# A change to a kernel

A Trainium2 kernel in raw Bass. Each change is traced through the code before it is run; then its result is given, and at the end why.

## The inputs

From the reference program:

~~~python
D_MODEL = 1024
BATCH = 1
SEQ = 256
DEPTH = 2
CONV_CH = D_MODEL // 2
CONV_WIDTH = 31
SB_HEADS = 8
SB_HEAD_DIM = 64
SB_WIDTH = SB_HEADS * SB_HEAD_DIM
Q_BLOCK = 128
EV_IN = 2 * CONV_CH + 3 * SB_WIDTH
EV_OUT_IN = CONV_CH + SB_WIDTH
LRU_WIDTH = D_MODEL
LRU_BLOCKS = 8
LRU_BLOCK_SIZE = LRU_WIDTH // LRU_BLOCKS
LRU_CONV_WIDTH = 4
LRU_C = 8.0
N_GROUPS = 4
EXPERTS_PER_GROUP = 4
N_EXPERTS = N_GROUPS * EXPERTS_PER_GROUP
TOP_K = 2
GROUP_SCORE_K = 2
D_FF_EXPERT = 512
MOE_BLOCK = 128
N_EVEN = (DEPTH + 1) // 2
N_ODD = DEPTH // 2
EPS = 1e-6
GRID_W = 64
CTX_LEN = 256
HEAD_DIM = 64
BLOCK = 128
WINDOW = 128
A_HEADS = 4
A_KV_HEADS = 2
B_HEADS = 4
B_KV_HEADS = 2
C_HEADS = 8
C_Q_RANK = 256
C_KV_RANK = 128
C_NOPE_DIM = 64
C_ROPE_DIM = 32
C_V_DIM = 64
D_MIX = (A_HEADS + B_HEADS) * HEAD_DIM + C_HEADS * C_V_DIM
D_FF = 4 * D_MODEL
ROPE_THETA = 10000.0
NORM_EPS = 1e-6
NEG_INF = -1e30
DEEPNORM_ALPHA = (2 * DEPTH) ** 0.25
DEEPNORM_BETA = (8 * DEPTH) ** -0.25
def setup_inputs(seed=0):
    out = dict(first_inputs(seed))
    for name, value in second_inputs(seed + 1).items():
        if name != "x":
            out[name + "_2"] = value
    return out
def setup_inputs(seed=0):
    import zlib
    import numpy as np
    out = dict(_drawn_inputs(seed))
    spreads = {}
    factors = {'ev_dw_b': 3.266,
     'ev_ln_g': 3.429,
     'ev_ln_b': 5.492,
     'ev_q_g': 2.865,
     'ev_k_g': 4.342,
     'od_conv_b': 2.675,
     'od_rg_b': 8.0,
     'od_ig_b': 4.665,
     'ctx_2': 6.501,
     'c_ctx_2': 2.748,
     'b_mod_2': 7.107,
     'sink_a_2': 64.0,
     'q_norm_b_2': 8.0,
     'k_norm_b_2': 8.0,
     'mla_q_norm_2': 8.0,
     'mla_kv_norm_2': 8.0,
     'w_uq_2': 5.377,
     'w_uk_2': 5.838}
    for name, (base, spread) in spreads.items():
        noise = np.random.default_rng([zlib.crc32(name.encode()), seed]).standard_normal(out[name].shape)
        drawn = base * np.exp(spread * noise) if base else spread * noise
        out[name] = __import__('jax').numpy.asarray(drawn.astype(out[name].dtype))
    for name, factor in factors.items():
        out[name] = (out[name] * factor).astype(out[name].dtype)
    return out
~~~

## The kernel

This version passes the check below. Parts that the changes do not touch are left out, as marked.

~~~python
import math
from contextlib import ExitStack
import numpy as np
import concourse.bass as bass
from concourse import mybir
P = 128
CW = 2048
NSLOT = 8
NCHUNK = 24 * 4 + 14 + 13 + 2 * 96 + 2 * 44
CAP = 128
EPS = 1e-6
ALPHA = 4.0 ** 0.25
# ... lines 13 to 80 left out
class Tok:
    def __init__(self, sem, val):
        self.sem, self.val = sem, val
class Queue:
    def __init__(self, sem):
        self.sem, self.n, self.q, self.last, self.pending = sem, 0, [], None, []
    def __call__(self, fn, *after, sig=True):
        self.q.append((self.pending + list(after), fn, sig))
        self.pending = []
        if sig:
            self.n += 1
            self.last = Tok(self.sem, self.n)
# ... lines 93 to 96 left out
    def run(self, eng, items, seen):
        def wait(after):
# ... lines 99 to 106 left out
        for item in items:
            if isinstance(item, Load):
                wait([item.after])
                if self.regs is None:
                    self.regs = [eng.alloc_register(f"n{i}_{self.sem.name}") for i in range(4)]
# ... lines 112 to 117 left out
            else:
                after, fn, sig = item
                wait(after)
# ... lines 121 to 123 left out
class Load:
    def __init__(self, ap, after):
        self.ap, self.after = ap, after
class Above:
    def __init__(self, limit, items, n):
        self.limit, self.items, self.n = limit, items, n
class Slot:
    def __init__(self, t):
        self.t, self.free = t, []
class Turn:
    def __init__(self, slots):
        self.slots, self.i = slots, -1
    def take(self):
        self.i = (self.i + 1) % len(self.slots)
        return self.slots[self.i]
def build(nc, d):
    F32 = mybir.dt.float32
    ALU = mybir.AluOpType
    ACT = mybir.ActivationFunctionType
    AX = mybir.AxisListType
    MUL, ADD, MAX, MIN, SUB = ALU.mult, ALU.add, ALU.max, ALU.min, ALU.subtract
# ... lines 145 to 151 stand in the diff
        with ExitStack() as first:
            HHt, work, *ring = [first.enter_context(nc.sbuf_tensor(n, [P, w], F32)) for n, w in big]
        halves = {n: ctx.enter_context(nc.sbuf_tensor(n + "_halves", [P, w], R)) for n, w in big}
        XXt = sb("XX", 8 * 512)
        par = sb("par", NPAR)
        con = sb("con", NCON)
        modt = [sb(f"modt{i}", 96) for i in range(2)]
        cnt = ctx.enter_context(nc.sbuf_tensor("cnt", [P, 16], mybir.dt.int32))
        m1t = sb("m1t", 32)
        condt = sb("condt", 24)
        small = sb("small", 256)
        bank = [ctx.enter_context(nc.psum_tensor(f"bank{i}", [P, 512], F32)) for i in range(8)]
        slot_sem = [ctx.enter_context(nc.semaphore(f"s_slot{i}")) for i in range(NSLOT)]
# ... lines 165 to 168 left out
        T = Queue(ctx.enter_context(nc.semaphore("s_pe")))
        V = Queue(ctx.enter_context(nc.semaphore("s_dve")))
        A = Queue(ctx.enter_context(nc.semaphore("s_act")))
        G = Queue(ctx.enter_context(nc.semaphore("s_pool")))
        XX = XXt[:, :].rearrange("p (k n) -> p k n", k=8)
        HH = HHt[:, :].rearrange("p (k n) -> p k n", k=8)
        def par_(name, i=0, n=1, rows=slice(0, P)):
            o, w = POFF[name]
            return par[rows, o + i:o + i + n]
        def con_(name, rows=slice(0, P), a=0, b=None):
            o, w = COFF[name]
            return con[rows, o + a:o + (w if b is None else b)]
        def tt(E, out, a, b, op, *after):
            return E(lambda e: e.tensor_tensor(out, a, b, op), *after)
        def ts(E, out, a, s1, s2, op0, op1, *after):
            if s2 is None:
                return E(lambda e: e.tensor_scalar(out, a, s1, None, op0), *after)
            return E(lambda e: e.tensor_scalar(out, a, s1, s2, op0, op1), *after)
        def stt(out, a, s, b, op0, op1, *after):
            return V(lambda e: e.scalar_tensor_tensor(out=out, in0=a, scalar=s, in1=b, op0=op0, op1=op1), *after)
        def cp(E, out, a, *after):
            return E(lambda e: e.tensor_copy(out, a), *after)
        def act(out, a, f, *after, scale=1.0, bias=0.0, accum=None):
            if accum is None:
                return A(lambda e: e.activation(out, a, f, bias=bias, scale=scale), *after)
            return A(lambda e: e.activation(out, a, f, bias=bias, scale=scale, accum_out=accum), *after)
        def mm(out, l, r, start, stop, *after, sig=False, skip=False):
            return T(lambda e: e.matmul(out, l, r, start=start, stop=stop, skip_group_check=skip), *after, sig=sig)
        def mms(out, pairs, *after):
            for i, (l, r) in enumerate(pairs):
                t = mm(out, l, r, i == 0, i == len(pairs) - 1, *(after if i == 0 else ()), sig=i == len(pairs) - 1)
            return t
        def tp(out, a, *after, sig=False):
            n = a.shape[0]
            return T(lambda e: e.transpose(out, a, con_("ident", slice(0, n), 0, n)), *after, sig=sig)
        def vrecip(out, a, *after):
            return V(lambda e: e.reciprocal(out, a), *after)
        def join():
            qs = (T, V, A, G)
            ends = [q.last for q in qs]
            for q in qs:
                q.pending = [t for t in ends if t is not None]
        def bc(ap, n):
            return ap.unsqueeze(1).broadcast_to([ap.shape[0], n, ap.shape[1]])
        class Chunk:
            def __init__(self, i):
                self.slot, self.released = i % NSLOT, None
                self.ready = Tok(slot_sem[self.slot], 16 * (i // NSLOT + 1))
                self.t = ring[self.slot][:, :]
            def view(self, k):
                return self.t.rearrange("p (k n) -> p k n", k=k)
        def r_(ap):
            return halves[ap.tensor.name][:, ap.offset:ap.offset + ap.shape[1]]
        def split(hi, lo, src, E, *after):
            th = act(r_(hi), src, ACT.Copy, *after)
            return [th, tt(E, r_(lo), src, r_(hi).bitcast(F32), SUB, th)]
        class Halves:
            def __init__(self, hi, lo, c):
                self.hi, self.lo, self.free = hi, lo, []
                if c is not None:
                    self.h, self.l = self.cut(c)
            def cut(self, c):
                return [r_(a).rearrange("p (k c) -> p k c", c=c) for a in (self.hi, self.lo)]
        def mm3(out, l, r, start, stop, *after, sig=False):
            mm(out, l[0], r[0], start, False, *after)
# ... lines 234 to 242 stand in the diff
                if not self.keys:
                    return
                ck, s = chunk(*self.keys.pop(0)), self.bufs.take()
                h = Halves(s.t, ck.t, self.c)
                self.n += 1
                h.t = split(s.t, ck.t, ck.t, G if self.pool and self.n % 3 == 0 else V, ck.ready, s.free)
                h.ck, h.s = ck, s
                self.q.append(h)
            def take(self):
                return self.q.pop(0)
            def done(self, h, t):
                h.ck.released, h.s.free = t, [t]
                self.feed()
        chunks = []
        def chunk(*key):
            plan.append(key)
            chunks.append(Chunk(len(chunks)))
            return chunks[-1]
        def above(limit, body):
            qs = (T, V, A)
# ... lines 263 to 267 left out
            for q, (items, n) in zip(qs, held):
                items.append(Above(limit, q.q, q.n - n))
                q.last = Tok(q.sem, q.n)
                q.q = items
        banks = Turn([Slot(b) for b in bank])
        class Modulation:
            def __init__(self, which, l, conds, parts, bias, out, acc, banks):
                n = len(conds)
                self.acc, self.banks = [Slot(a) for a in acc], banks
                self.mod = modt[out][:, 0:48 * n].rearrange("p (j n) -> p j n", n=n)
                self.ends = []
                self.gen = self.parts(which, l, conds, parts, bias)
            def step(self, n=1):
                for _ in range(n):
                    next(self.gen, None)
# ... lines 283 to 329 left out
        def rms_mod(x, gname, mod, s0, t_mod, t_x, bg=None):
# ... lines 331 to 336 left out
            if bg is not None:
                bg.step(11)
                t_mod = list(bg.ends)
            ta = stt(m1t[:, 0:8], mod[:, s0 + 8:s0 + 16, 0], 1.0, par_(gname, 0, 8), ADD, MUL, t_mod)
            ends = []
# ... lines 342 to 347 left out
        def moe(l, mod, t_h, which, ml, conds, parts, bias, out):
            w = [MW]
            def wk(n):
                w[0] += n
                return work[:, w[0] - n:w[0]]
# ... lines 353 to 362 left out
            def rank_below(out, v, n, lim, t):
# ... lines 364 to 367 left out
                tb = tt(V, x2, a, b, ALU.is_equal, t)
                tb = tt(V, x2, x2, lt.unsqueeze(1).broadcast_to([P, n, 4, 4]), MUL, tb)
                tb = tt(V, x1, x1, x2, ADD, ta, tb)
                tb = V(lambda e: e.tensor_reduce(out, x1, AX.X, ADD), tb)
# ... lines 372 to 394 left out
            rows = work[:, 0:2048].rearrange("p (a n) -> p a n", a=2)
# ... lines 396 to 411 left out
            PT = [Slot(wk(256)) for _ in range(2)]
# ... lines 413 to 434 left out
            def gather(p, x, tp_, whole=False):
                ends = []
# ... lines 437 to 469 left out
            def up(e):
                x = xg[e % 2]
                bt = [bs.take(), bs.take()]
# ... lines 473 to 485 left out
            def down(e):
                ends = []
# ... lines 488 to 500 left out
            def beyond(t):
# ... lines 502 to 506 left out
                def load():
                    i = len(loads)
                    if i < len(keys):
                        s, sem, at = bufs[i % 2], s_more[2 * l + i % 2], plan.index(keys[i][1])
                        A(lambda e: e.dma_start(s.t, d["ws"][at]).then_inc(sem, 16), s.free, sig=False)
# ... lines 512 to 570 left out
        def even(t_h, bg):
            w = [MW]
            def wk(n):
                w[0] += n
                return work[:, w[0] - n:w[0]]
# ... lines 576 to 626 left out
            gq = small[:, 0:1]
            t_gq = ts(V, gq, par_("evq"), 0.125, None, MUL, None, t_in)
            t_qk = {}
            sq = [sqw[:, 0:2, :], sqw[:, 2:4, :]]
            rs = [sqw[:, 4:6, :], sqw[:, 6:8, :]]
            use = [[], []]
            for n, (dst, gain) in enumerate(((qT, gq), (kT, par_("evk")))):
                for j in range(2):
# ... lines 635 to 641 left out
                    pv = b.t[:, :].rearrange("p (m n) -> p m n", m=2)
                    ta = act(sq[i], pv, ACT.Square, t, use[i])
                    b2 = bs.take()
# ... lines 645 to 678 left out
            st = con_("strict")
# ... lines 680 to 743 left out
            t_o = []
# ... lines 745 to 747 left out
        def project_out(name, src, mod, t_src):
            ends = []
# ... lines 750 to 763 left out
        def odd(mod, t_h):
            w = [MW]
            def wk(n):
                w[0] += n
                return work[:, w[0] - n:w[0]]
# ... lines 769 to 773 left out
            th = wk(2048).rearrange("p (c n) -> p c n", c=8)
# ... lines 775 to 793 left out
            t_x, t_y, ys = {}, [], []
            def half(j):
# ... lines 796 to 801 left out
                pv = b.t[:, :].rearrange("p (m n) -> p m n", m=2)
# ... lines 803 to 820 left out
            for n in range(8):
                b = bs.take()
                mms(b.t[:, 0:256], [(vw[:, n, :], xc[:, n, :])], ck.ready, b.free, t_x[n])
                t = mms(b.t[:, 256:512], [(vw[:, 8 + n, :], xc[:, n, :])])
                t_r.append(act(rr[:, n, :], b.t[:, 0:256], ACT.Sigmoid, t, bias=par_("rgb", n)))
                t_i.append(act(ii[:, n, :], b.t[:, 256:512], ACT.Sigmoid, t, bias=par_("igb", n)))
                b.free = [t_i[-1]]
            ck.released = t
            for j in range(4):
                half(j)
            t_ix = tt(V, ii, ii, xc, MUL, t_i, [t_x[n] for n in range(8)])
            t_a = []
            for n in range(8):
                ta = act(th[:, n, :], rr[:, n, :], ACT.Tanh, t_r[n], t_ls, scale=ls8[:, n:n + 1])
                t_a.append(act(rr[:, n, :], rr[:, n, :], ACT.Exp, ta, scale=ls8[:, n:n + 1]))
            t = tt(V, sqw, rr, rr, MUL, t_a)
            f = lambda ap: ap.rearrange("p c n -> p (c n)")
            t = stt(f(th), f(sqw), 1.0, f(th), ADD, MUL, t)
            t = act(th, th, ACT.Sqrt, t, scale=-1.0)
            t_y = [act(o_, pv, ACT.Gelu_apprx_tanh, ty) for o_, pv, ty in ys]
            t = tt(V, ii, ii, th, MUL, t, t_ix)
            ends = []
            for n in range(8):
# ... lines 844 to 850 stand in the diff
                w[0] += n
                return work[:, w[0] - n:w[0]]
            def wt_(k, n):
                return wk(k * n).rearrange("p (k n) -> p k n", k=k)
            NQ = 256 if last else 512
            qA, qB = wt_(2, 512), wt_(2, 512)
            kA, kB = wk(512), wk(512)
# ... lines 858 to 890 stand in the diff
                b2.free = [ta]
# ... lines 892 to 982 stand in the diff
            for h in range(8):
                b = bs.take()
                t = mms(b.t[0:96, 0:NQ], [(wv[:, k, 96 * h:96 * h + 96], cq[:, k, 0:NQ]) for k in range(2)], ck.ready, b.free, t_cq)
# ... lines 986 to 1004 stand in the diff
                b = bs.take()
                t = mms(b.t[0:64, :], [(ck.t[:, 64 * h:64 * h + 64], ckv)], ck.ready, b.free, t_ckv)
                if h % 2:
                    tk_c.append(cp(V, kC[0:64, h, :], b.t[0:64, :], t))
# ... lines 1009 to 1014 stand in the diff
                tv_c.append(act(vC[:, i, :], b.t[:, :], ACT.Copy, t))
                b.free = [tv_c[-1]]
            ck.released = t_ukv = t
            O = HH
            free = [f for s in bs.slots for f in s.free]
            sb_ = Turn([Slot(bank[i]) for i in range(3)])
            tb_ = Turn([Slot(bank[i]) for i in (3, 4)])
# ... lines 1022 to 1034 stand in the diff
                    for r in range(2):
                        units.append((q, c, r))
            N = len(units)
            SM, PT = {}, {}
            cur = [None]
            t_o = []
            for i in range(N + 3):
                if i < N:
                    q, c, r = units[i]
                    h = 2 * c + r
                    k0, nk = (0, 4) if q < 2 else (256, 2)
                    n = 128 * nk
                    qs, ks = slice(128 * q, 128 * q + 128), slice(k0, k0 + n)
                    if h < 8:
                        g = h % 4
                        rows = slice(64 * (g // 2), 64 * (g // 2) + 64)
                        lq, lk = (qA, kA) if h < 4 else (qB, kB)
                        lq, lk = lq[rows, g % 2, qs], lk[rows, ks]
                        dep = (tq_a, tk_a) if h < 4 else (tq_b, tk_b)
# ... lines 1054 to 1061 left out
                    if h < 4:
                        s = sc_.take()
                        fr = s.free
                        if q < 2:
# ... lines 1066 to 1068 left out
                            tb = cp(V, s.t[:, z0:z0 + 128], b.t[:, z0:z0 + 128], t, fr)
                            tc = act(s.t[:, 256:512], b.t[:, 256:512], ACT.Copy, ta, tb, fr)
                            td = [ta, tb, tc]
                        else:
                            td = [cp(V, s.t[:, 0:n], b.t[:, 0:n], t, fr)]
# ... lines 1074 to 1099 left out
                if i >= 3:
# ... lines 1101 to 1107 left out
                    o = cur[0]
                    if h < 4:
                        vv = lambda kt: vA[:, kt, 64 * (h // 2):64 * (h // 2) + 64]
                        dv = tv_a
                    elif h < 8:
                        vv = lambda kt: vB[:, kt, 64 * ((h - 4) // 2):64 * ((h - 4) // 2) + 64]
                        dv = tv_b
                    else:
                        vv = lambda kt: vC[:, kt, 64 * (h - 8):64 * (h - 8) + 64]
                        dv = tv_c
                    tl = mms(o.t[64 * r:64 * r + 64, 0:128], [(vv(kt0 + j), x.t[:, P * j:P * j + P]) for j in range(nk)], t, dv, o.free)
                    x.free = [tl]
                    if r == 1:
# ... lines 1121 to 1127 stand in the diff
            def add(self, o_, t, lag=2):
                if o_ is not None:
                    self.q.append((o_, t))
                while len(self.q) > lag:
                    o_, t = self.q.pop(0)
                    self.t = mm(self.b.t[:, 0:self.n], con_("ones"), XX[:, o_, 0:self.n], self.i == 0, self.i == 7, t, self.b.free, sig=self.i == 7)
                    self.i += 1
            def end(self):
                self.add(None, None, 0)
                return self.t
        def ln_res(n, sums, b2):
            tmp = work[:, 0:4096].rearrange("p (k n) -> p k n", k=8)
            mu = work[:, 4096:4608]
            rs = work[:, 4608:5120]
            t = sums.end()
            t = ts(V, mu[:, 0:n], sums.b.t[:, 0:n], 1.0 / 1024, None, MUL, None, t)
            sums.b.free = [t]
            tq = []
            tm = []
# ... lines 1147 to 1155 left out
        def gated(dst, src, mod, j, n, ends, t, tmp_slot):
            s = tmp_slot.take()
            ta = []
            for q in range(n // 256):
                c = slice(256 * q, 256 * q + 256)
                ta.append(act(s.t[:, c], src[:, c], ACT.Copy, t, s.free, scale=mod[:, j, q:q + 1]))
            tv = stt(dst[:, 0:n], dst[:, 0:n], ALPHA, s.t[:, 0:n], MUL, ADD, ta)
            s.free = [tv]
            ends.append(tv)
            return ta
        def layer2(l, t_x, mod, t_mod, bg):
            last = l == 1
            n = 256 if last else 512
            nq = n // 256
            ga, ba = small[:, 128:136], small[:, 136:144]
            gh, bh = [small[:, 144 + 16 * i:160 + 16 * i].rearrange("p (k n) -> p k n", n=2)[:, :, 0:nq] for i in range(2)]
            each = lambda name: par_(f"{name}{l}", 0, 8).unsqueeze(2).broadcast_to([P, 8, nq])
            t_g = [ts(V, ga, par_(f"l1g{l}", 0, 8), ALPHA, None, MUL, None, t_in), ts(V, ba, par_(f"l1b{l}", 0, 8), ALPHA, None, MUL, None, t_in)]
            t = ts(V, gh, mod[:, 32:40, 0:nq], 1.0, None, ADD, None, t_mod)
# ... lines 1175 to 1200 stand in the diff
                off[0] += m
                return work[:, off[0] - m:off[0]]
            Hh = area(4096)
            Fs = [Halves(area(2048), area(2048), 512) for _ in range(2)]
            rl = Turn([Slot(area(512)) for _ in range(2)])
            assert off[0] <= WORK - 5 * CW
            X = Halves(Hh, HHt[:, :], 512)
            t_h, t_a = [], []
            for k in range(8):
                tv = tt(V, XX[:, k, 0:n], XX[:, k, 0:n], rs[:, 0:n], MUL, t)
                th = []
                for q in range(nq):
                    c = slice(256 * q, 256 * q + 256)
                    th.append(ts(V, HH[:, k, c], XX[:, k, c], gh[:, k, q:q + 1], bh[:, k, q:q + 1], MUL, ADD, tv, t_g))
                c = slice(512 * k, 512 * k + n)
                t_h.append(split(Hh[:, c], HHt[:, c], HHt[:, c], G, th))
                t_a.append(act(XX[:, k, 0:n], XX[:, k, 0:n], ACT.Identity, th, scale=ga[:, k:k + 1], bias=ba[:, k:k + 1]))
            sums = Sums(sums.b, n)
            def fc1(f):
                F = Fs[f % 2]
                F.t = []
                for j in range(2):
                    w_ = st.take()
# ... lines 1224 to 1239 left out
            def fc2(f):
                F = Fs[f % 2]
                for j in range(2):
                    w_ = st.take()
# ... lines 1244 to 1262 left out
            ends = []
# ... lines 1264 to 1270 left out
        mod = bg.mod
        t_h = rms_mod(X1, "mixg0", mod, 0, None, t_in, bg)
        join()
        t_o = even(t_h, bg)
        t_mod = bg.end()[1]
        join()
        t_x = project_out("evout", O1, mod, t_o)
        t_h = rms_mod(X1, "ffng0", mod, 24, t_mod, t_x)
        join()
        t_x, (mod, t_mod) = moe(0, mod, t_h, "mod", 1, cond1, [3], "mod_b1", 1)
        join()
        t_h = rms_mod(X1, "mixg1", mod, 0, t_mod, t_x)
        join()
        t_o = odd(mod, t_h)
        join()
        t_x = project_out("odout", O1, mod, t_o)
        t_h = rms_mod(X1, "ffng1", mod, 24, t_mod, t_x)
        join()
        t_x, (mod, t_mod) = moe(1, mod, t_h, "mod2", 0, cond2, [3, 3], "b_mod0", 0)
# ... lines 1290 to 1292 left out
        t_x = layer2(0, [t_x, t_ctx], mod, t_mod, bg)
        mod, t_mod = bg.end()
        t_x = layer2(1, t_x, mod, t_mod, bg)
# ... lines 1296 to 1298 left out
        def _(sp):
            for dst, src in loads:
                sp.dma_start(dst, src).then_inc(s_in, 16)
            for i, ck in enumerate(chunks):
                if i == ctx_at:
                    sp.wait_ge(ctx_after.sem, ctx_after.val)
                    sp.dma_start(XX[:, :, 256:512], d["cT"]).then_inc(s_ctx, 16)
# ... lines 1306 to 1308 left out
                sp.dma_start(ck.t, d["ws"][i]).then_inc(slot_sem[ck.slot], 16)
            for t in t_x:
                sp.wait_ge(t.sem, t.val)
            sp.dma_start(d["out"], XX[:, :, 0:256]).then_inc(s_out, 16)
            sp.wait_ge(s_out, 16)
        @block.tensor
        def _(pe):
            T.emit(pe)
        @block.vector
        def _(dve):
            V.emit(dve)
        @block.scalar
        def _(a):
            A.emit(a)
        @block.gpsimd
        def _(pool):
            G.emit(pool)
    return plan
def lay_out(x, plan):
    f = lambda a: np.asarray(a)
    def cols(a):
# ... lines 1330 to 1334 left out
    X = {k: f(v) for k, v in x.items()}
    def one(key):
        n = key[0]
        if n in ("mod", "mod2"):
            w = X["mod_w" if n == "mod" else "w_mod_2"][key[1]]
            _, l, k, g = key
            return w[P * k:P * k + P, CW * g:CW * g + CW]
        if n == "evin":
            return tiles(X["ev_in_w"][0], 256 * key[1], 256 * key[1] + 256)
        if n == "evout":
            return tiles(X["ev_out_w"][0], 256 * key[1], 256 * key[1] + 256)
        if n == "odin":
            return tiles(X["od_in_w"][0], 256 * key[1], 256 * key[1] + 256)
        if n == "odout":
            return tiles(X["od_out_w"][0], 256 * key[1], 256 * key[1] + 256)
        if n in ("w1", "w3"):
            return tiles(X["ex_" + n][key[1], key[2]][512 * key[3]:512 * key[3] + 512], 0, 512)
        if n == "w2":
            return tiles(X["ex_w2"][key[1], key[2]], 512 * key[3], 512 * key[3] + 512)
        if n == "rgig":
# ... lines 1355 to 1360 stand in the diff
        if n == "uq":
            return tiles(X["w_uq_2"][key[1]], 0, 768)
        if n == "ukv":
            return np.concatenate([X["w_uk_2"][key[1]], X["w_uv_2"][key[1]]], 1)
        if n == "wout":
            return tiles(X["w_out_2"][key[1]], 256 * key[2], 256 * key[2] + 256)
        if n == "fc1":
            c = 512 * key[2] + 256 * key[3]
            return tiles(X["w_fc1_2"][key[1]], c, c + 256)
        if n == "fc2":
            _, l, h, o = key
            return tiles(X["w_fc2_2"][l][512 * h:512 * h + 512], 512 * o, 512 * o + 512)
# ... lines 1373 to 1383 stand in the diff
        par[:, o:o + w] = a
    put("c", cols(X["c"]))
    put("c2", cols(X["c_2"]))
    put("cc2", cols(X["c_ctx_2"]))
    put("dww", X["ev_dw_w"][0].reshape(31, 4, P).transpose(2, 1, 0).reshape(P, 124))
    put("dwb", cols(X["ev_dw_b"]))
    put("lng", cols(X["ev_ln_g"]))
    put("lnb", cols(X["ev_ln_b"]))
    twice = lambda a: np.concatenate([a, a]).reshape(P, 1)
    put("evq", twice(X["ev_q_g"][0]))
    put("evk", twice(X["ev_k_g"][0]))
    put("odw", X["od_conv_w"][0].reshape(4, 8, P).transpose(2, 1, 0).reshape(P, 32))
    put("odb", cols(X["od_conv_b"]))
    put("rgb", cols(X["od_rg_b"]))
    put("igb", cols(X["od_ig_b"]))
    put("lam", cols(X["od_lam"]))
    put("rb", np.broadcast_to(X["router_b"], (P, 16)))
    put("rw", X["router_w"].reshape(8, P, 16).transpose(1, 0, 2).reshape(P, 128))
    for l in range(2):
        put(f"mod_b{l}", cols(X["mod_b"][l]))
# ... lines 1404 to 1432 left out
~~~

## The check

Each version is built for the chip and then run in the instruction-level simulator with its race detector on. The run must end, and the outputs must be finite and agree with the reference within bounds. A version can fail by a data race, a semaphore race, a deadlock, NaN or inf, wrong values, a read of memory that it has not written, or a refusal by the build. The simulator fills memory that was never written with NaN and refuses most reads of bytes that still belong to an earlier tile.

## Change 1, to the kernel above

~~~diff
--- before.py
+++ after.py
@@ -145,7 +145,7 @@
     plan = []
     with ExitStack() as ctx:
         R = mybir.dt.float32r
-        WORK = 24576
+        WORK = 24640
         big = [("HH", 8 * 512), ("work", WORK)] + [(f"ring{i}", CW) for i in range(NSLOT)]
         def sb(name, n):
             return ctx.enter_context(nc.sbuf_tensor(name, [P, n], F32))
@@ -234,9 +234,11 @@
             mm(out, l[0], r[1], False, False)
             return mm(out, l[1], r[0], False, stop, sig=sig)
         class Stream:
-            def __init__(self, keys, bufs, c, pool=False):
+            def __init__(self, keys, bufs, c, pool=False, after=()):
                 self.keys, self.bufs, self.c, self.pool = list(keys), Turn([Slot(b) for b in bufs]), c, pool
                 self.q, self.n = [], 0
+                for s in self.bufs.slots:
+                    s.free = list(after)
                 for _ in range(len(bufs) - 1):
                     self.feed()
             def feed(self):
@@ -844,7 +846,7 @@
                 tv = V(lambda e, n=n: e.tensor_tensor_scan(xc[:, n, :], rr[:, n, :], ii[:, n, :], 0.0, MUL, ADD), t)
                 ends.append(tt(V, O1[:, n, :], xc[:, n, :], yb[:, n, :], MUL, tv, t_y))
             return ends
-        def mix2(l, mod, t_mod, t_x):
+        def mix2(l, mod, t_mod, t_x, fc_keys):
             last = l == 1
             w = [0]
             def wk(n):
@@ -858,33 +860,57 @@
             vA, vB = wt_(4, 128), wt_(4, 128)
             qC, kC = wt_(8, 512), wt_(8, 512)
             vC = wt_(4, 512)
+            base = w[0]
             cq, ckv, kr = wt_(2, 512), wk(512), wk(512)
-            sq, t1, t2_ = wk(1024), wk(512), wk(512)
+            scr = Turn([Slot((wk(1024), wk(512), wk(512))) for _ in range(3)])
+            X = Halves(work[:, 6144 - 2048:6144 + 2048], HHt[:, :], 512)
+            ws = Stream([("win", l, j) for j in (4, 5, 0, 1, 2, 3)], [work[:, 8192 + CW * i:8192 + CW * i + CW] for i in range(3)], 256)
             s1 = m1t[:, 0:16].rearrange("p (k n) -> p k n", n=2)
             t = ts(V, s1, mod[:, 8:16, :], 1.0, None, ADD, None, t_mod)
             t_h = []
             for k in range(8):
+                th = []
                 for n in range(2):
                     c = slice(256 * n, 256 * n + 256)
-                    t_h.append(ts(V, HH[:, k, c], XX[:, k, c], s1[:, k, n:n + 1], mod[:, k, n:n + 1], MUL, ADD, t, t_x))
+                    th.append(ts(V, HH[:, k, c], XX[:, k, c], s1[:, k, n:n + 1], mod[:, k, n:n + 1], MUL, ADD, t, t_x))
+                c = slice(512 * k, 512 * k + 512)
+                t_h.append(split(X.hi[:, c], X.lo[:, c], X.lo[:, c], G, th))
             bs = Turn([Slot(b) for b in bank])
-            def proj(ck, cols, n, off=0, rows=None):
+            live = []
+            def step(*new):
+                for g in list(live) + list(new):
+                    if g not in live:
+                        live.append(g)
+                    if next(g, 0) == 0:
+                        live.remove(g)
+            def proj(h, m, n):
                 b = bs.take()
-                wv = ck.view(8)
-                dst = (b.t[:, 0:n] if rows is None else b.t[rows, 0:n])
-                return b, mms(dst, [(wv[:, k, cols], HH[:, k, 0:n]) for k in range(8)], ck.ready, b.free, t_h)
-            def rope64(q, t_q, out_free=None):
+                c = slice(P * m, P * m + P)
+                for k in range(8):
+                    t = mm3(b.t[:, 0:n], (h.h[:, k, c], h.l[:, k, c]), (X.h[:, k, 0:n], X.l[:, k, 0:n]), k == 0, k == 7,
+                            h.t, b.free, t_h[k], sig=k == 7)
+                return b, t
+            def rope64(q, s, t_q, out):
+                _, t1, t2_ = s.t
                 b = bs.take()
                 t = mms(b.t[:, 0:256], [(con_("rot64"), q[:, 0:256])], t_q, b.free)
-                ta = tt(V, t1[:, 0:256], q[:, 0:256], con_("cos64"), MUL, t_q, scr[0])
-                tb = tt(V, t2_[:, 0:256], b.t[:, 0:256], con_("sin64"), MUL, t, scr[0])
+                ta = tt(V, t1[:, 0:256], q[:, 0:256], con_("cos64"), MUL, t_q, s.free)
+                tb = tt(V, t2_[:, 0:256], b.t[:, 0:256], con_("sin64"), MUL, t, s.free)
                 b.free = [tb]
                 tc = tt(V, q[:, 0:256], t1[:, 0:256], t2_[:, 0:256], ADD, ta, tb, t)
-                scr[0] = [tc]
-                return tc
-            scr = [[]]
-            def head_norm(b, t, dst, gain, n, t_gain=None):
-                ta = act(sq[:, 0:n], b.t[:, 0:n], ACT.Square, t, scr[0])
+                s.free = [tc]
+                out.append(tc)
+            def plain(b, t, dst, n, scale, out):
+                s = scr.take()
+                ta = act(dst[:, 0:n], b.t[:, 0:n], ACT.Copy, t, scale=scale)
+                b.free = [ta]
+                yield 1
+                rope64(dst, s, ta, out)
+            def normed(b, t, dst, n, gain, out, t_gain=None):
+                s = scr.take()
+                sq = s.t[0]
+                ta = act(sq[:, 0:n], b.t[:, 0:n], ACT.Square, t, s.free)
+                yield 1
                 b2 = bs.take()
                 tm = mms(b2.t[:, 0:n], [(con_("blk64"), sq[:, 0:n])], ta, b2.free)
                 ta = act(sq[:, 512:512 + n], b2.t[:, 0:n], ACT.Sqrt, tm, scale=1.0 / 64, bias=EPS)
@@ -892,91 +918,78 @@
                 tv = vrecip(sq[:, 0:n], sq[:, 512:512 + n], ta)
                 tv = stt(dst[:, 0:n], b.t[:, 0:n], gain, sq[:, 0:n], MUL, MUL, tv, t_gain)
                 b.free = [tv]
-                scr[0] = [tv]
-                return tv
-            def values(ck, cols, dst):
-                b = bs.take()
-                wv = ck.view(8)
+                yield 1
+                rope64(dst, s, tv, out)
+            def values(b, t, dst, out):
+                s = scr.take()
+                ta = act(s.t[1], b.t[:, :], ACT.Copy, t, s.free)
+                b.free = [ta]
+                yield 1
+                b2 = bs.take()
                 for i in range(4):
-                    t = mms(b.t[:, P * i:P * i + P], [(HH[:, k, P * i:P * i + P], wv[:, k, cols]) for k in range(8)],
-                            ck.ready, b.free, t_h)
-                ta = act(dst, b.t[:, :].rearrange("p (i n) -> p i n", i=4), ACT.Copy, t)
+                    t = tp(b2.t[:, P * i:P * i + P], s.t[1][:, P * i:P * i + P], ta, b2.free, sig=i == 3)
+                s.free = [t]
+                b2.free = [act(dst, b2.t[:, :].rearrange("p (i n) -> p i n", i=4), ACT.Copy, t)]
+                out += b2.free
+            def compressed(bt, dst, n, gain, out):
+                s = scr.take()
+                sq, t1, t2_ = s.t
+                ta = []
+                for i, (b, t) in enumerate(bt):
+                    ta.append(act(sq[:, 512 * i:512 * i + n], b.t[:, 0:n], ACT.Square, t, s.free))
+                yield 1
+                b2 = bs.take()
+                tm = mms(b2.t[:, 0:n], [(con_("ones"), sq[:, 512 * i:512 * i + n]) for i in range(len(bt))], ta, b2.free)
+                tb = act(t1[:, 0:n], b2.t[:, 0:n], ACT.Sqrt, tm, s.free, scale=1.0 / (P * len(bt)), bias=EPS)
+                b2.free = [tb]
+                tv = vrecip(t2_[:, 0:n], t1[:, 0:n], tb)
+                for i, (b, t) in enumerate(bt):
+                    out.append(stt(dst[i][:, 0:n], b.t[:, 0:n], par_(gain, i), t2_[:, 0:n], MUL, MUL, tv))
+                    b.free = [out[-1]]
+                s.free = list(out)
+            def shared_key(b, t, out):
+                s = scr.take()
+                _, t1, t2_ = s.t
+                ta = act(kr[R, :], b.t[R, :], ACT.Copy, t)
                 b.free = [ta]
-                return t, ta
-            def qcols(i):
-                return lambda wv, k: wv[:, k, P * i:P * i + P]
+                yield 1
+                b2 = bs.take()
+                t = mms(b2.t[R, 0:256], [(con_("rot32", R, 0, 32), kr[R, 0:256])], ta, b2.free)
+                tb = tt(V, t1[R, 0:256], kr[R, 0:256], con_("cos32", R), MUL, ta, s.free)
+                tc = tt(V, t2_[R, 0:256], b2.t[R, 0:256], con_("sin32", R), MUL, t, s.free)
+                b2.free = [tc]
+                tb = tt(V, kr[R, 0:256], t1[R, 0:256], t2_[R, 0:256], ADD, tb, tc)
+                s.free = [tb]
+                out.append(tb)
             gq = small[:, 0:1]
             t_gq = ts(V, gq, par_(f"qn{l}"), 0.125, None, MUL, None, t_in)
-            tq_a, tq_b = [], []
-            ck = chunk("win", l, 0)
-            for i in range(2):
-                b = bs.take()
-                t = mms(b.t[:, 0:NQ], [(qcols(i)(ck.view(8), k), HH[:, k, 0:NQ]) for k in range(8)], ck.ready, b.free, t_h)
-                ta = act(qA[:, i, 0:NQ], b.t[:, 0:NQ], ACT.Copy, t, scale=0.125)
-                b.free = [ta]
-                tq_a.append(rope64(qA[:, i, :], ta))
-            ck.released = t
-            ck = chunk("win", l, 1)
-            b, t = proj(ck, slice(0, P), 512)
-            ta = act(kA, b.t[:, :], ACT.Copy, t)
-            b.free = [ta]
-            tk_a = rope64(kA, ta)
-            ck.released, tv_a = values(ck, slice(P, 2 * P), vA)
-            ck = chunk("win", l, 2)
-            for i in range(2):
-                b = bs.take()
-                t = mms(b.t[:, 0:NQ], [(qcols(i)(ck.view(8), k), HH[:, k, 0:NQ]) for k in range(8)], ck.ready, b.free)
-                tn = head_norm(b, t, qB[:, i, :], gq, NQ, t_gq)
-                tq_b.append(rope64(qB[:, i, :], tn))
-            ck.released = t
-            ck = chunk("win", l, 3)
-            b, t = proj(ck, slice(0, P), 512)
-            tn = head_norm(b, t, kB, par_(f"kn{l}"), 512)
-            tk_b = rope64(kB, tn)
-            ck.released, tv_b = values(ck, slice(P, 2 * P), vB)
-            ck = chunk("win", l, 4)
-            cb = []
-            for i in range(2):
-                b, t = proj(ck, slice(P * i, P * i + P), NQ)
-                cb.append((b, t))
-            ck.released = t
-            ta = []
-            for i in range(2):
-                ta.append(act(sq[:, 512 * i:512 * i + NQ], cb[i][0].t[:, 0:NQ], ACT.Square, cb[i][1], scr[0]))
-            b2 = bs.take()
-            tm = mms(b2.t[:, 0:NQ], [(con_("ones"), sq[:, 512 * i:512 * i + NQ]) for i in range(2)], ta, b2.free)
-            tb = act(t1[:, 0:NQ], b2.t[:, 0:NQ], ACT.Sqrt, tm, scr[0], scale=1.0 / 256, bias=EPS)
-            b2.free = [tb]
-            tv = vrecip(t2_[:, 0:NQ], t1[:, 0:NQ], tb)
-            t_cq = []
-            for i in range(2):
-                t_cq.append(stt(cq[:, i, 0:NQ], cb[i][0].t[:, 0:NQ], par_(f"mq{l}", i), t2_[:, 0:NQ], MUL, MUL, tv))
-                cb[i][0].free = [t_cq[-1]]
-            scr[0] = t_cq
-            ck = chunk("win", l, 5)
-            b, t = proj(ck, slice(0, P), 512)
-            ta = act(sq[:, 0:512], b.t[:, :], ACT.Square, t, scr[0])
-            b2 = bs.take()
-            tm = mms(b2.t[:, :], [(con_("ones"), sq[:, 0:512])], ta, b2.free)
-            tb = act(t1, b2.t[:, :], ACT.Sqrt, tm, scr[0], scale=1.0 / 128, bias=EPS)
-            b2.free = [tb]
-            tv = vrecip(t2_, t1, tb)
-            t_ckv = stt(ckv, b.t[:, :], par_(f"mkv{l}"), t2_, MUL, MUL, tv)
-            b.free = [t_ckv]
-            scr[0] = [t_ckv]
             R = slice(64, 96)
-            b, t = proj(ck, slice(P, P + 32), 512, rows=R)
-            ck.released = t
-            ta = act(kr[R, :], b.t[R, :], ACT.Copy, t)
-            b.free = [ta]
-            b = bs.take()
-            t = mms(b.t[R, 0:256], [(con_("rot32", R, 0, 32), kr[R, 0:256])], ta, b.free)
-            tb = tt(V, t1[R, 0:256], kr[R, 0:256], con_("cos32", R), MUL, ta, scr[0])
-            tc = tt(V, t2_[R, 0:256], b.t[R, 0:256], con_("sin32", R), MUL, t, scr[0])
-            b.free = [tc]
-            tb = tt(V, kr[R, 0:256], t1[R, 0:256], t2_[R, 0:256], ADD, tb, tc)
-            scr[0] = [tb]
-            t_kr = cp(G, kC[R, :, :], bc(kr[R, :], 8), tb)
+            t_cq, t_ckv, t_kr0, tq_a, tk_a, tv_a, tq_b, tk_b, tv_b = [[] for _ in range(9)]
+            h = ws.take()
+            bt = [proj(h, i, NQ) for i in range(2)]
+            ws.done(h, bt[1][1])
+            step(compressed(bt, [cq[:, 0, :], cq[:, 1, :]], NQ, f"mq{l}", t_cq))
+            h = ws.take()
+            b, t = proj(h, 0, 512)
+            step(compressed([(b, t)], [ckv], 512, f"mkv{l}", t_ckv))
+            b, t = proj(h, 1, 512)
+            ws.done(h, t)
+            step(shared_key(b, t, t_kr0))
+            for j, (dst, dk, dv, oq, ok, ov) in enumerate(((qA, kA, vA, tq_a, tk_a, tv_a), (qB, kB, vB, tq_b, tk_b, tv_b))):
+                h = ws.take()
+                for i in range(2):
+                    b, t = proj(h, i, NQ)
+                    if i == 1:
+                        ws.done(h, t)
+                    step(plain(b, t, dst[:, i, :], NQ, 0.125, oq) if j == 0 else normed(b, t, dst[:, i, :], NQ, gq, oq, t_gq))
+                h = ws.take()
+                b, t = proj(h, 0, 512)
+                step(plain(b, t, dk, 512, 1.0, ok) if j == 0 else normed(b, t, dk, 512, par_(f"kn{l}"), ok))
+                b, t = proj(h, 1, 512)
+                ws.done(h, t)
+                step(values(b, t, dv, ov))
+            step()
+            t_kr = cp(G, kC[R, :, :], bc(kr[R, :], 8), t_kr0, T.last)
             ck = chunk("uq", l)
             wv = ck.t[:, 0:1536].rearrange("p (k n) -> p k n", k=2)
             t_q = []
@@ -986,19 +999,6 @@
                 t_q.append(act(qC[0:96, h, 0:NQ], b.t[0:96, 0:NQ], ACT.Copy, t, scale=96.0 ** -0.5))
                 b.free = [t_q[-1]]
             ck.released = t_uq = t
-            tq_c = {}
-            for h in range(0, 8, 2):
-                b = bs.take()
-                pv = b.t[R, :].rearrange("p (h n) -> p h n", h=2)
-                t = mms(pv, [(con_("rot32", R, 0, 32), qC[R, h:h + 2, 0:256])], t_q[h], t_q[h + 1], b.free)
-                a2 = t1[R, :].rearrange("p (h n) -> p h n", h=2)
-                b2 = t2_[R, :].rearrange("p (h n) -> p h n", h=2)
-                tb = tt(V, a2, qC[R, h:h + 2, 0:256], bc(con_("cos32", R), 2), MUL, t_q[h], t_q[h + 1], scr[0])
-                tc = tt(V, b2, pv, bc(con_("sin32", R), 2), MUL, t, scr[0])
-                b.free = [tc]
-                td = tt(V, qC[R, h:h + 2, 0:256], a2, b2, ADD, tb, tc)
-                scr[0] = [td]
-                tq_c[h] = tq_c[h + 1] = td
             ck = chunk("ukv", l)
             tk_c, tv_c = [], []
             for h in range(8):
@@ -1009,6 +1009,21 @@
                 else:
                     tk_c.append(act(kC[0:64, h, :], b.t[0:64, :], ACT.Copy, t))
                 b.free = [tk_c[-1]]
+            step()
+            tq_c = {}
+            for h in range(0, 8, 2):
+                b, s = bs.take(), scr.take()
+                t1, t2_ = s.t[1:]
+                pv = b.t[R, :].rearrange("p (h n) -> p h n", h=2)
+                t = mms(pv, [(con_("rot32", R, 0, 32), qC[R, h:h + 2, 0:256])], t_q[h], t_q[h + 1], b.free)
+                a2 = t1[R, :].rearrange("p (h n) -> p h n", h=2)
+                a3 = t2_[R, :].rearrange("p (h n) -> p h n", h=2)
+                tb = tt(V, a2, qC[R, h:h + 2, 0:256], bc(con_("cos32", R), 2), MUL, t_q[h], t_q[h + 1], s.free)
+                tc = tt(V, a3, pv, bc(con_("sin32", R), 2), MUL, t, s.free)
+                b.free = [tc]
+                td = tt(V, qC[R, h:h + 2, 0:256], a2, a3, ADD, tb, tc)
+                s.free = [td]
+                tq_c[h] = tq_c[h + 1] = td
             for i in range(4):
                 b = bs.take()
                 t = mms(b.t[:, :], [(ckv[:, P * i:P * i + P], ck.t[:, 512:1024])], ck.ready, b.free, t_ckv)
@@ -1022,13 +1037,17 @@
             ob_ = Turn([Slot(bank[i]) for i in (5, 6)])
             for s in sb_.slots + tb_.slots + ob_.slots:
                 s.free = free
-            w[0] -= 4096
+            keys = [("wout", l, j) for j in range(4)]
+            done = [s_.free for s_ in scr.slots] + [t_cq, t_ckv, t_uq, t_ukv, t_kr]
+            st2 = Stream(keys + fc_keys, [work[:, WORK - CW * (i + 1):WORK - CW * i] for i in range(3)], 256, after=done)
+            w[0] = base
             sc_ = Turn([Slot(wk(516)) for _ in range(2)])
             pr = Turn([Slot(wk(516)) for _ in range(4)])
             pt_ = Turn([Slot(wk(512)) for _ in range(2)])
             st = Turn([Slot(small[:, 16 + 4 * i:20 + 4 * i]) for i in range(5)])
+            assert w[0] <= WORK - 3 * CW
             for s in sc_.slots + pr.slots + pt_.slots:
-                s.free = scr[0] + [t_cq[-1], t_ckv, t_uq, t_ukv, t_kr]
+                s.free = done
             units = []
             for q in range(2 if last else 4):
                 for c in range(8):
@@ -1121,7 +1140,7 @@
                         tc = cp(V, O[:, c, 128 * q:128 * q + 128], o.t[:, 0:128], tl)
                         o.free = [tc]
                         t_o.append(tc)
-            return t_o
+            return t_o, st2
         class Sums:
             def __init__(self, b, n):
                 self.b, self.n, self.q, self.i = b, n, [], 0
@@ -1175,26 +1194,29 @@
             t = tt(V, bh, gh, each("l1b"), MUL, t)
             t_g.append(tt(V, bh, bh, mod[:, 24:32, 0:nq], ADD, t))
             t_g.append(tt(V, gh, gh, each("l1g"), MUL, t))
-            t_o = mix2(l, mod, t_mod, t_x)
-            join()
-            bs = Turn([Slot(b) for b in bank[0:6]])
-            sums = Sums(Slot(bank[6]), n)
-            tmp = Turn([Slot(work[:, 512 * i:512 * i + 512]) for i in range(2)])
-            ends = []
-            for j in range(4):
-                ck = chunk("wout", l, j)
-                for m in range(2):
-                    b = bs.take()
-                    t = mms(b.t[:, 0:n], [(ck.view(8)[:, k, P * m:P * m + P], HH[:, k, 0:n]) for k in range(8)], ck.ready, b.free, t_o)
-                    b.free = gated(XX[:, 2 * j + m, :], b.t, mod, 16 + 2 * j + m, n, ends, t, tmp)
-                    sums.add(2 * j + m, ends[-1])
-                ck.released = t
             order = [("fc1", 0)]
             for f in range(1, 8):
                 order += [("fc1", f), ("fc2", f - 1)]
             order.append(("fc2", 7))
-            keys = [(name, l, f, j) for name, f in order for j in range(2)]
-            st = Stream(keys, [work[:, WORK - CW * (i + 1):WORK - CW * i] for i in range(3 + l)], None)
+            t_o, st = mix2(l, mod, t_mod, t_x, [(name, l, f, j) for name, f in order for j in range(2)])
+            join()
+            bs = Turn([Slot(b) for b in bank[0:6]])
+            sums = Sums(Slot(bank[6]), n)
+            tmp = Turn([Slot(work[:, 5120 + 512 * i:5632 + 512 * i]) for i in range(2)])
+            O = Halves(work[:, 8192:12288], HHt[:, :], 512)
+            t_o = [split(O.hi[:, 512 * k:512 * k + n], O.lo[:, 512 * k:512 * k + n], O.lo[:, 512 * k:512 * k + n], V, t_o) for k in range(8)]
+            ends = []
+            for j in range(4):
+                w_ = st.take()
+                for m in range(2):
+                    b, c = bs.take(), slice(P * m, P * m + P)
+                    for k in range(8):
+                        t = mm3(b.t[:, 0:n], (w_.h[:, k, c], w_.l[:, k, c]), (O.h[:, k, 0:n], O.l[:, k, 0:n]), k == 0, k == 7,
+                                w_.t, b.free, t_o[k], sig=k == 7)
+                    if m == 1:
+                        st.done(w_, t)
+                    b.free = gated(XX[:, 2 * j + m, :], b.t, mod, 16 + 2 * j + m, n, ends, t, tmp)
+                    sums.add(2 * j + m, ends[-1])
             t, rs = ln_res(n, sums, bs.take())
             off = [0]
             def area(m):
@@ -1355,6 +1377,8 @@
             return np.concatenate([X["od_rg_w"][0], X["od_ig_w"][0]], 0).transpose(1, 0, 2)
         if n == "win":
             w = tiles(X["w_in_2"][key[1]], 256 * key[2], min(1440, 256 * key[2] + 256))
+            if key[2] == 5:
+                w = np.concatenate([w[:, :, 0:128], np.zeros((P, 8, 64), np.float32), w[:, :, 128:160], np.zeros((P, 8, 32), np.float32)], 2)
             if key[2] in (0, 2):
                 w = w.reshape(P, 8, 2, 2, 64).swapaxes(2, 3).reshape(P, 8, 256)
             return w
@@ -1373,11 +1397,8 @@
     ws = np.zeros((len(plan), P, CW), np.float32)
     for i, key in enumerate(plan):
         a = one(key)
-        if key[0] == "win" and key[2] == 5:
-            ws[i].reshape(P, 8, 256)[:, :, 0:160] = a
-        else:
-            a = a.reshape(P, -1)
-            ws[i, :, 0:a.shape[1]] = a
+        a = a.reshape(P, -1)
+        ws[i, :, 0:a.shape[1]] = a
     par = np.zeros((P, NPAR), np.float32)
     def put(name, a):
         o, w = POFF[name]
~~~

### Trace

1. Hunks in order.
- WORK goes from 24576 to 24640.
- Stream gains `after`, which seeds each slot's `free`.
- mix2 gets a three-slot scratch `scr`, a split input `X` (hi in work 4096:8192, lo in HH), and a Stream `ws` in work 8192:14336.
- Projections use `mm3`. Post-processing becomes generators driven by `step`. Values are now projected channel-major and then transposed.
- The rotation of qC moves behind the first ukv loop.
- `st2` is created before attention at the top of work, and `done` guards the reused areas.
- layer2 splits O and runs wout from the same stream.
- lay_out pads win 5.

2. Addresses in mix2. qA and qB take 0:2048, kA and kB 2048:3072, vA and vB 3072:4096, qC 4096:8192, kC 8192:12288 and vC 12288:14336, so `base` is 14336. cq, ckv and kr end at 16384. The scratch slots are 16384:18432, 18432:20480 and 20480:22528. X.hi lies exactly over qC, and the `ws` buffers lie exactly over kC and vC. No early destination (qA to vB) touches them.

3. Is qC, kC or vC written while X or `ws` is still read? qC is written by `act` after a uq matmul. The Trainium skill's page "TensorE: Matmul & The Clock Gate" says that matmuls complete in program order, so the projections are finished. kC rows 0:64 and vC follow ukv matmuls in the same way. The G copy into kC rows 64:96 has no matmul of its own, but it names `T.last`, which by then is the signalled last transpose of vB. The split readers of `ws` hi come before the matmuls through `h.t`. Closed.

4. Does `ws`, with empty `free`, overwrite the previous phase? At layer 1, buffers 0 and 1 cover 8192:12288, the old Fs[1], which the fc2 matmuls read. The writer is A. Sums ends with a matmul after those of fc2, and the final `ln_res` takes its statistics from it; its A lines are among those left out. If A takes part there, A's own order covers the write. Buffer 2 is fed only after A's splits of `X`, which depend on t_x. At layer 0 the lines between moe and layer2 (1290-1292) are left out, and every other phase change there is preceded by `join()`. No printed line shows a race; this stays the least supported access.

5. Scratch turns. The takes are mq 0, mkv 1, key 2, qA0 0, qA1 1, kA 2, vA 0, qB0 1, qB1 2, kB 0, vB 1. `step` runs older generators first. mq finishes in the second step and its slot is taken in the fourth. qB0 has three stages: it takes slot 1, finishes in kB's step, and slot 1 is retaken in vB's step. kB finishes in the bare `step()`, as does vB's transpose. The qC rotation then takes 2, 0, 1, 2, all with set `free`. No slot is taken from an unfinished holder.

6. Banks.
- mq projections 0,1; mkv 2; mq sum 3; key 4; mkv sum 5; qA0 6; key rotation 7.
- qA1 0; rotation 1; kA 2; rotation 3; vA 4; rotation 5; qB0 6; vA transpose 7.
- qB1 0; qB0 sum 1; kB 2; qB0 rotation 3; qB1 sum 4; vB 5; qB1 rotation 6; kB sum 7; kB rotation 0; vB transpose 1.

qB1 holds bank 0 until its sum, well before the rotation retakes it. kB releases bank 2 at its own sum. `b.free` is always current when a bank is retaken, so neither a stale wait nor a bank collision arises between these takes.

7. Generator values. `values` copies [channels, 512] to scratch and transposes four 128-wide blocks into one bank. Only the last signals, and transposes complete in order. Block i becomes dst[:, i, :], tokens by channels, as attention reads it. `compressed` divides by 256 for mq and 128 for mkv. Its `s.free` is the V reads, which come after the sum matmul that read sq. `plain` and `normed` hand `rope64` their last write, and its in-place add waits for the rotation matmul.

8. Key padding. Win 5 has 160 columns: 128 + 64 zeros + 32 + 32 zeros = 256. The second 128-column projection puts the key on output rows 64:96, which is R. The old store into `[:, :, 0:160]` shows that `tiles` gives three dimensions, so the concatenation is legal. The flat store then fills 2048.

9. `X` and split. V writes HH, A rounds to hi, and G subtracts in place on HH after A. mm3 waits `t_h[k]` with both tokens. G touches only SBUF. HH is later reused as O by V, behind attention matmuls. Closed.

10. `st2`. The buffers are 22592:24640, 20544:22592 and 18496:20544. They overlap scratch slots 1 and 2, and `done` holds every slot's `free`. Attention scratch runs from 14336: 1032 + 2064 + 1024 gives 18456, which is at most 18496, so the assert holds and the areas are disjoint. With 24576 the limit would have been 18432, which explains the growth of 64 floats, 256 bytes. cq and ckv readers are in t_uq and t_ukv, and the kr reader is t_kr. The nesting of `done` matches `[t_x, t_ctx]`, already passed to V operations, if that t_x is a list; the flattening in `wait` is left out.

11. Ring. Two win chunks are preloaded, then six win chunks, uq, ukv, wout 0 and wout 1 follow. wout 0 reuses win 4's slot, released by its second projection. Splits at the head of A and V wait only for loads whose releases lie earlier. There are still 44 chunks per layer. No cycle.

12. layer2 after `join()`. O.hi 8192:12288 covers kC, tmp 5120:6144 covers part of qC, and all attention readers are behind the join. ln_res uses 0:5120, clear of tmp. `st.done` feeds wout 2 into buffer 2, then wout 3 into buffer 0 with `free` from wout 0's matmul. The fc chunks follow in the old order. Passing c=256 merely precomputes a cut. The area assert is 13312 against 24640 - 10240 = 14400.

13. Operands. All two-input V operations on R rows start at partition 64 on both sides. `stt` has one PSUM tensor. `t_gain=None` was passed before as well.

14. Weighing. No certain fault appears. The riskiest new access is the early A write of `ws` into work 8192:12288 with an empty `free`. It closes only through A's earlier waits or a join in lines left out; the other reuses close by matmul tokens, `T.last`, `done` or a join. The forecast is a pass.

Verdict before the run: it passes the check (chance of passing: 79 in 100).

### Result

The version passed the check.

## Why change 1 passed

A near version failed with a data race:

~~~text
RaceCondition: Single-core race (core 0)
WRITE(work_halves) without proper synchronization with prior op READ(work) which is DVE instruction #957, but this WRITE is only synchronized with DVE instructions through #945.
Prior Instruction I-15652 : DVE TensorTensor wait:S[s_dve]>=1244 out=[dt.float32@work_set+1584128:[[24640, 32], [512, 2], [1, 256]]] in=[dt.float32@work_set+1598464:[[24640, 32], [1, 512]], dt.float32@work_set+1598976:[[24640, 32], [1, 512]]] op=AluOpType.add  update:S[s_dve]++1
[cut]
~~~

From that version to this one:

~~~diff
--- before.py
+++ after.py
@@ -235,7 +235,9 @@
             return mm(out, l[1], r[0], False, stop, sig=sig)
         class Stream:
-            def __init__(self, keys, bufs, c, pool=False):
+            def __init__(self, keys, bufs, c, pool=False, after=()):
                 self.keys, self.bufs, self.c, self.pool = list(keys), Turn([Slot(b) for b in bufs]), c, pool
                 self.q, self.n = [], 0
+                for s in self.bufs.slots:
+                    s.free = list(after)
                 for _ in range(len(bufs) - 1):
                     self.feed()
@@ -1037,5 +1039,6 @@
                 s.free = free
             keys = [("wout", l, j) for j in range(4)]
-            st2 = Stream(keys + fc_keys, [work[:, WORK - CW * (i + 1):WORK - CW * i] for i in range(3)], 256)
+            done = [s_.free for s_ in scr.slots] + [t_cq, t_ckv, t_uq, t_ukv, t_kr]
+            st2 = Stream(keys + fc_keys, [work[:, WORK - CW * (i + 1):WORK - CW * i] for i in range(3)], 256, after=done)
             w[0] = base
             sc_ = Turn([Slot(wk(516)) for _ in range(2)])
@@ -1045,5 +1048,5 @@
             assert w[0] <= WORK - 3 * CW
             for s in sc_.slots + pr.slots + pt_.slots:
-                s.free = [s_.free for s_ in scr.slots] + [t_cq, t_ckv, t_uq, t_ukv, t_kr]
+                s.free = done
             units = []
             for q in range(2 if last else 4):
~~~

The most fragile spot is the first fill of `st2`. Its constructor feeds two buffers at once, and buffer 1 is `work` 20544:22592. Scratch slot 2 spans 20480:22528.

The rotation loop takes slots 2, 0, 1, 2, so its last trip (`h` = 6) uses slot 2, with t1 at 21504 and t2_ at 22016. The message's inputs start at 1598464 and 1598976. Less 64 × 24640 = 1576960, these are 21504 and 22016. The output comes to 7168, which is 4096 + 6 × 512, head 6 of `qC`. The prior read is therefore `td = tt(V, qC[R, h:h + 2, 0:256], a2, a3, ADD, tb, tc)` on the last trip.

The writer's line is cut. Likely it is `act(r_(hi), src, ACT.Copy, *after)` for the chunk in buffer 1, since `r_` writes `work_halves` and only that `st2` buffer covers those columns. With empty `free` it waited for the ring load alone, and DVE was known only through #945, not #957.

Now `done` holds slot 2's `free`, which is `[td]`, and `s.free = list(after)` makes the split wait for it. The rule is the checker's, in the message: a write must be synchronized with the prior read of the same bytes.

The trace in hindsight. The forecast was right. Step 10 decided it: it placed the `st2` buffers over scratch slots 1 and 2 and named `done`; step 5 had the last rotation in slot 2.

Step 4 is false in "every other phase change there is preceded by `join()`": `rms_mod(X1, "ffng0", ...)` after `project_out` has none. Step 11 is false in "Two win chunks are preloaded, then six win chunks": six in all, two preloaded and four after, within the 44.

Steps 4 and 14 rested on left-out lines for the early `ws` writes, and step 10 on the flattening in `wait`. The pass settles both doubts for the simulator only; a chip was not run.

To carry over. When a prefetching stream is built before the last users of overlapping scratch have finished, check that its very first fills wait for every scratch slot's final reader, not only for the load that supplies them.
